# Layer 0 entry reworked: host-transposed input, RMS scale applied after the Q/K/V projections, one shared activation layout

A Trainium2 kernel in Tile, reviewed for correctness before it was run.

## The reference

~~~python
import jax, jax.numpy as jnp
from jax import lax
import numpy as np
D_MODEL = 1024
BATCH = 1
SEQ = 256
DEPTH = 2
MIX_WIDTH = D_MODEL // 2
RET_HEADS = 4
RET_V_DIM = MIX_WIDTH // RET_HEADS
RET_QK_DIM = RET_V_DIM // 2
RET_CHUNK = 128
SC_WIDTH = MIX_WIDTH
SC_KERNEL = 3
CF_WIDTH = MIX_WIDTH
CF_KERNEL = 31
N_BRANCH = 3
D_FF = int(round(8 * D_MODEL / 3 / 256)) * 256
FFN_KERNEL = 3
ROPE_BASE = 10000.0
EPS = 1e-6
IN_SIZES = [RET_HEADS * RET_QK_DIM, RET_HEADS * RET_QK_DIM, MIX_WIDTH, MIX_WIDTH,
            SC_WIDTH, SC_WIDTH, SC_WIDTH, CF_WIDTH, CF_WIDTH, N_BRANCH * D_MODEL]
IN_WIDTH = sum(IN_SIZES)
kernel_name = "hybrid_retention_shortconv_conformer_gated_block"
def rmsnorm(x, g):
    xf = x.astype(jnp.float32)
    y = xf * lax.rsqrt(jnp.mean(xf * xf, axis=-1, keepdims=True) + EPS)
    return (y * g.astype(jnp.float32)).astype(x.dtype)
def layernorm(x, g, b):
    xf = x.astype(jnp.float32)
    mu = jnp.mean(xf, axis=-1, keepdims=True)
    xc = xf - mu
    y = xc * lax.rsqrt(jnp.mean(xc * xc, axis=-1, keepdims=True) + EPS)
    return (y * g.astype(jnp.float32) + b.astype(jnp.float32)).astype(x.dtype)
def causal_dwconv(x, w, b=None):
    K, C = w.shape
    xp = jnp.pad(x, ((0, 0), (K - 1, 0), (0, 0)))
    y = lax.conv_general_dilated(xp, w.astype(x.dtype)[:, None, :], window_strides=(1,),
                                 padding='VALID', dimension_numbers=('NWC', 'WIO', 'NWC'),
                                 feature_group_count=C)
    if b is not None:
        y = y + b.astype(x.dtype)
    return y
def rotary(x, pos):
    half = x.shape[-1] // 2
    inv = ROPE_BASE ** (-jnp.arange(half, dtype=jnp.float32) / half)
    ang = pos.astype(jnp.float32)[:, None] * inv[None, :]
    cos = jnp.cos(ang)[None, :, None, :]
    sin = jnp.sin(ang)[None, :, None, :]
    x1, x2 = x[..., :half], x[..., half:]
    return jnp.concatenate([x1 * cos - x2 * sin, x2 * cos + x1 * sin], axis=-1)
def retention_chunkwise(q, k, v):
    B, S, H, dk = q.shape
    dv = v.shape[-1]
    C = RET_CHUNK
    N = S // C
    gamma = 1.0 - jnp.exp2(-5.0 - jnp.arange(H, dtype=jnp.float32))
    log_g = jnp.log(gamma)
    i = jnp.arange(C, dtype=jnp.float32)
    diff = i[:, None] - i[None, :]
    decay = jnp.where(diff[None] >= 0,
                      jnp.exp(jnp.maximum(diff, 0.0)[None] * log_g[:, None, None]), 0.0)
    zeta = jnp.exp((C - 1.0 - i)[None, :] * log_g[:, None])
    xi = jnp.exp((i + 1.0)[None, :] * log_g[:, None])
    chunk_decay = jnp.exp(C * log_g)
    def chunks(t):
        return t.reshape(B, N, C, H, t.shape[-1]).transpose(0, 3, 1, 2, 4)
    qc, kc, vc = chunks(q), chunks(k), chunks(v)
    scores = jnp.einsum('bhncd,bhnmd->bhncm', qc, kc) * decay[None, :, None]
    o_inner = jnp.einsum('bhncm,bhnme->bhnce', scores, vc)
    kv = jnp.einsum('bhnmd,bhnme->bhnde', kc * zeta[None, :, None, :, None], vc)
    def step(R, kv_n):
        return chunk_decay[None, :, None, None] * R + kv_n, R
    _, R_prev = lax.scan(step, jnp.zeros((B, H, dk, dv), jnp.float32), jnp.moveaxis(kv, 2, 0))
    R_prev = jnp.moveaxis(R_prev, 0, 2)
    o_cross = jnp.einsum('bhncd,bhnde->bhnce', qc, R_prev) * xi[None, :, None, :, None]
    return (o_inner + o_cross).transpose(0, 2, 3, 1, 4).reshape(B, S, H, dv)
def head_groupnorm(o):
    mu = jnp.mean(o, axis=-1, keepdims=True)
    oc = o - mu
    return oc * lax.rsqrt(jnp.mean(oc * oc, axis=-1, keepdims=True) + EPS)
def setup_inputs(seed: int = 0) -> dict:
    key = jax.random.key(seed)
    ks = jax.random.split(key, 20)
    f32 = jnp.float32
    def w(k, shape, fan_in):
        return jax.random.normal(k, shape, f32) * (fan_in ** -0.5)
    def gain(k, shape):
        return 1.0 + 0.02 * jax.random.normal(k, shape, f32)
    def small(k, shape):
        return 0.01 * jax.random.normal(k, shape, f32)
    L = DEPTH
    return {
        "x": jax.random.normal(ks[0], (BATCH, SEQ, D_MODEL), f32),
        "norm_mix_pre": gain(ks[1], (L, D_MODEL)),
        "norm_mix_post": gain(ks[2], (L, D_MODEL)),
        "norm_ffn_pre": gain(ks[3], (L, D_MODEL)),
        "norm_ffn_post": gain(ks[4], (L, D_MODEL)),
        "w_in": w(ks[5], (L, D_MODEL, IN_WIDTH), D_MODEL),
        "w_ret_out": w(ks[6], (L, MIX_WIDTH, D_MODEL), MIX_WIDTH),
        "sc_conv_w": w(ks[7], (L, SC_KERNEL, SC_WIDTH), SC_KERNEL),
        "w_sc_out": w(ks[8], (L, SC_WIDTH, D_MODEL), SC_WIDTH),
        "cf_conv_w": w(ks[9], (L, CF_KERNEL, CF_WIDTH), CF_KERNEL),
        "cf_conv_b": small(ks[10], (L, CF_WIDTH)),
        "cf_ln_g": gain(ks[11], (L, CF_WIDTH)),
        "cf_ln_b": small(ks[12], (L, CF_WIDTH)),
        "w_cf_out": w(ks[13], (L, CF_WIDTH, D_MODEL), CF_WIDTH),
        "w_o": w(ks[14], (L, D_MODEL, D_MODEL), D_MODEL),
        "w_up": w(ks[15], (L, D_MODEL, 2 * D_FF), D_MODEL),
        "ffn_conv_w": w(ks[16], (L, FFN_KERNEL, 2 * D_FF), FFN_KERNEL),
        "w_down": w(ks[17], (L, D_FF, D_MODEL), D_FF),
    }
def reference(x, norm_mix_pre, norm_mix_post, norm_ffn_pre, norm_ffn_post, w_in, w_ret_out,
              sc_conv_w, w_sc_out, cf_conv_w, cf_conv_b, cf_ln_g, cf_ln_b, w_cf_out, w_o,
              w_up, ffn_conv_w, w_down):
    B, S, D = x.shape
    dt = x.dtype
    pos = jnp.arange(S)
    split_idx = [int(c) for c in np.cumsum(IN_SIZES)[:-1]]
    for l in range(DEPTH):
        h = rmsnorm(x, norm_mix_pre[l])
        proj = h @ w_in[l].astype(dt)
        (q, k, v, g_ret, sc_b, sc_c, sc_x, cf_a, cf_b, gate_logits) = jnp.split(proj, split_idx, axis=-1)
        qh = rotary(q.astype(jnp.float32).reshape(B, S, RET_HEADS, RET_QK_DIM), pos)
        kh = rotary(k.astype(jnp.float32).reshape(B, S, RET_HEADS, RET_QK_DIM), pos) * (RET_QK_DIM ** -0.5)
        vh = v.astype(jnp.float32).reshape(B, S, RET_HEADS, RET_V_DIM)
        o = head_groupnorm(retention_chunkwise(qh, kh, vh)).reshape(B, S, MIX_WIDTH).astype(dt)
        y_ret = (jax.nn.silu(g_ret) * o) @ w_ret_out[l].astype(dt)
        u = causal_dwconv(sc_c * sc_x, sc_conv_w[l])
        y_sc = (sc_b * u) @ w_sc_out[l].astype(dt)
        glu = cf_a * jax.nn.sigmoid(cf_b)
        c = causal_dwconv(glu, cf_conv_w[l], cf_conv_b[l])
        c = jax.nn.silu(layernorm(c, cf_ln_g[l], cf_ln_b[l]))
        y_cf = c @ w_cf_out[l].astype(dt)
        gates = jax.nn.sigmoid(gate_logits).reshape(B, S, N_BRANCH, D)
        merged = gates[:, :, 0] * y_ret + gates[:, :, 1] * y_sc + gates[:, :, 2] * y_cf
        x = x + rmsnorm(merged @ w_o[l].astype(dt), norm_mix_post[l])
        h = rmsnorm(x, norm_ffn_pre[l])
        up = causal_dwconv(h @ w_up[l].astype(dt), ffn_conv_w[l])
        gate, val = jnp.split(up, 2, axis=-1)
        f = (jax.nn.silu(gate) * val) @ w_down[l].astype(dt)
        x = x + rmsnorm(f, norm_ffn_post[l])
    return x
_drawn_inputs = setup_inputs
def setup_inputs(seed=0):
    import zlib
    import numpy as np
    out = dict(_drawn_inputs(seed))
    spreads = {}
    factors = {'norm_ffn_post': 3.177, 'cf_conv_b': 2.687, 'cf_ln_b': 8.0, 'cf_ln_g': 3.803}
    for name, (base, spread) in spreads.items():
        noise = np.random.default_rng([zlib.crc32(name.encode()), seed]).standard_normal(out[name].shape)
        drawn = base * np.exp(spread * noise) if base else spread * noise
        out[name] = __import__('jax').numpy.asarray(drawn.astype(out[name].dtype))
    for name, factor in factors.items():
        out[name] = (out[name] * factor).astype(out[name].dtype)
    return out
~~~

## The kernel before

This version passed the check below.

~~~python
from contextlib import ExitStack
import numpy as np
import concourse.bass as bass
import concourse.tile as tile
from concourse import mybir
from concourse._compat import with_exitstack
F32 = mybir.dt.float32
F32R = mybir.dt.float32r
AF = mybir.ActivationFunctionType
ALU = mybir.AluOpType
P = 128
D = 1024
S = 256
NT = S // P
L = 2
MW = 512
H = 4
DK = 64
DV = 128
FF = 2816
KC = 31
KS = 3
EPS = 1e-6
NKT = D // P
NFB = FF // P
NPAIR = FF // 256
UNITS = 142
OFF_V, OFF_G = 512, 1024
OFF_SB, OFF_SC, OFF_SX = 1536, 2048, 2560
OFF_A, OFF_B, OFF_GATE = 3072, 3584, 4096
PW_SC = 0
PW_CF = PW_SC + 4 * KS
PW_CB = PW_CF + 4 * KC
PW_LG = PW_CB + 4
PW_LB = PW_LG + 4
PW_FF = PW_LB + 4
PW = PW_FF + 2 * NFB * KS
C_ID = 0
C_COS = C_ID + P
C_SIN = C_COS + NT * 32
C_DEC = C_SIN + NT * 64
CW = C_DEC + H * S
NB = 9
NRAW = 4
LOOK = 8
NFILL = 2
DLY = 3
WARM = 12
EXT = {77: "a", 79: "b", 81: "a", 1: "a", 3: "b"}
HALF = set(range(74, 88)) | set(range(0, 12))
TR0, TR1, TRF = 5, 0, 7
R1, R2 = 6, 4
BG_CF, BG_SC, BG_BR = 0.5, 1.1, 1.35
LN_PAUSE = 5
class Weights:
    def __init__(self, tc, wpool, rpool, w, ext):
        self.ext = ext
        self.tc, self.nc = tc, tc.nc
        self.wpool, self.rpool, self.w = wpool, rpool, w
        self.n = w.shape[0]
        self.raw, self.hi, self.lo = {}, {}, {}
        self.nd = self.np_ = self.cur = 0
        self.live = []
    def dma(self, upto):
        while self.nd <= min(upto, self.n - 1):
            r = self.rpool.tile([P, 1024], F32, name="raw", tag="raw")
            self.nc.sync.dma_start(out=r, in_=self.w[self.nd])
            self.raw[self.nd] = r
            self.nd += 1
    def pool(self, i):
        if i < UNITS and i < 70:
            return None
        return self.ext.get(i % UNITS)
    def pump(self, upto):
        oldest = self.live[0] if self.live else self.cur
        while self.np_ <= min(upto, self.n - 1):
            i = self.np_
            own = sum(1 for k in range(oldest, i + 1) if self.pool(k) is None)
            if own > NB:
                break
            self.dma(i + NRAW - 1 if i > 3 else i + 1)
            r = self.raw.pop(i)
            ext = self.pool(i)
            if ext is None:
                hi = self.wpool.tile([P, 1024], F32R, name="whi", tag="whi")
                lo = self.wpool.tile([P, 1024], F32R, name="wlo", tag="wlo")
            else:
                hi, lo = [ext[0].tile([P, 1024], F32R, name=n, tag=ext[1]) for n in ("xhi", "xlo")]
            n = 512 if i % UNITS in HALF else 1024
            for c in range(0, 1024, n):
                s = slice(c, c + n)
                self.nc.scalar.activation(out=hi[:, s], in_=r[:, s], func=AF.Copy)
                self.nc.vector.tensor_tensor(out=lo[:, s], in0=r[:, s], in1=hi[:, s].bitcast(F32),
                                             op=ALU.subtract)
            self.hi[i], self.lo[i] = hi, lo
            self.np_ += 1
    def get(self):
        i = self.cur
        self.live.append(i)
        self.cur += 1
        self.pump(i + LOOK)
        return i, self.hi[i], self.lo[i]
    def rel(self, i):
        self.live.remove(i)
        del self.hi[i], self.lo[i]
        self.pump(self.cur - 1 + LOOK)
@with_exitstack
def block_kernel(ctx: ExitStack, tc: tile.TileContext, x, w, gains, par, cst, out):
    nc = tc.nc
    PS = bass.MemoryType.PSUM
    const = ctx.enter_context(tc.tile_pool(name="const", bufs=1))
    rpool = ctx.enter_context(tc.tile_pool(name="rpool", bufs=NRAW))
    wpool = ctx.enter_context(tc.tile_pool(name="wpool", bufs=NB))
    actp = ctx.enter_context(tc.tile_pool(name="actp", bufs=11))
    big = ctx.enter_context(tc.tile_pool(name="big", bufs=7))
    gp = ctx.enter_context(tc.tile_pool(name="gp", bufs=2))
    sp = ctx.enter_context(tc.tile_pool(name="sp", bufs=8))
    tiny = ctx.enter_context(tc.tile_pool(name="tiny", bufs=8))
    mmp = ctx.enter_context(tc.tile_pool(name="mmp", bufs=4, space=PS))
    acp = ctx.enter_context(tc.tile_pool(name="acp", bufs=4, space=PS))
    borrow = {"a": (actp, "act"), "b": (big, "big")}
    W = Weights(tc, wpool, rpool, w, {k: borrow[v] for k, v in EXT.items()})
    def act_t():
        return actp.tile([P, 2, 2, S], F32R, name="act", tag="act")
    def big_t(shape):
        n = int(np.prod(shape))
        t = big.tile([P, 1024], F32, name="big", tag="big")
        v = t[:, :n]
        if len(shape) == 2:
            v = v.rearrange("p (a b) -> p a b", b=shape[1])
        return v
    def sm_t():
        return sp.tile([P, 512], F32, name="sm", tag="sm")
    def tn_t(n=2):
        t = tiny.tile([P, 8], F32, name="tn", tag="tn")
        return t[:, :n]
    def mm_t():
        return mmp.tile([P, 512], F32, name="mm", tag="mm")
    def ac_t():
        return acp.tile([P, 512], F32, name="ac", tag="ac")
    def v2(t):
        return t.rearrange("p (a b) -> p a b", b=S)
    def v4(t):
        return t.rearrange("p (a b) -> p a b", b=P)
    def split(src, hi, lo):
        nc.scalar.activation(out=hi, in_=src, func=AF.Copy)
        nc.vector.tensor_tensor(out=lo, in0=src, in1=hi.bitcast(F32), op=ALU.subtract)
    xs = const.tile([P, NT, D], F32, name="xs")
    cs = const.tile([P, CW], F32, name="cs")
    ps_ = const.tile([P, L * PW], F32, name="par")
    mhalf = const.tile([P, 8], F32, name="mhalf")
    for j in range(2):
        nc.sync.dma_start(out=xs[:, 0, j * 512:(j + 1) * 512], in_=x[0:P, j * 512:(j + 1) * 512])
    def load_gain(l, k):
        g = gp.tile([P, D], F32, name="gain", tag="gain")
        nc.sync.dma_start(out=g, in_=gains[l, k:k + 1, :].broadcast_to([P, D]))
        return g
    nc.sync.dma_start(out=cs[:, :C_COS], in_=cst[:, :C_COS])
    g_pre0 = gp.tile([P, D], F32, name="gain", tag="gain")
    for j in range(2):
        sl = slice(j * 512, (j + 1) * 512)
        nc.sync.dma_start(out=g_pre0[:, sl], in_=gains[0, 0:1, sl].broadcast_to([P, 512]))
    nc.vector.memset(mhalf, -0.5)
    warm = const.tile([P, 512], mybir.dt.bfloat16, name="warm")
    nc.vector.memset(warm, 0.0)
    wps = mm_t()
    for _ in range(WARM):
        nc.tensor.matmul(wps, warm[:, 0:P], warm, start=True, stop=True)
    ident = cs[:, C_ID:C_ID + P]
    cos = [cs[:, C_COS + 32 * t:C_COS + 32 * (t + 1)] for t in range(NT)]
    sin = [cs[:, C_SIN + 64 * t:C_SIN + 64 * (t + 1)].rearrange("p (a b) -> p a b", b=32)
           for t in range(NT)]
    dec = cs[:, C_DEC:C_DEC + H * S].rearrange("p (h n) -> p h n", n=S)
    def preload(func, after):
        nc.scalar.activation(out=tn_t(1), in_=after, func=func)
    def rsq(ss, n=1):
        r = tn_t(n)
        nc.gpsimd.tensor_tensor(out=r, in0=ss, in1=mhalf[:, :n], op=ALU.pow)
        return r
    def sum_sq(src2):
        ss = tn_t(2)
        for j, s in enumerate(src2):
            junk = sp.tile([P, 512], F32, name="junk", tag="junk", bufs=1)
            nc.scalar.activation(out=junk, in_=s, func=AF.Square, scale=1.0 / 32.0,
                                 accum_out=ss[:, j:j + 1])
        s1 = tn_t(1)
        nc.vector.tensor_scalar(out=s1, in0=ss[:, 0:1], scalar1=ss[:, 1:2], scalar2=EPS,
                                op0=ALU.add, op1=ALU.add)
        return s1
    def hb(ap, j):
        return ap[:, j * 512:(j + 1) * 512]
    def new_hT():
        return [actp.tile([P, NT, 2, 2, P], F32R, name="act", tag="act") for _ in range(4)]
    def prenorm(t, gain):
        xt = xs[:, t, :]
        r = rsq(sum_sq([hb(xt, 0), hb(xt, 1)]))
        xg = big_t([D])
        for j in range(2):
            nc.vector.scalar_tensor_tensor(out=hb(xg, j), in0=hb(xt, j), scalar=r,
                                           in1=hb(gain, j), op0=ALU.mult, op1=ALU.mult)
        return xg
    def to_hT(t, xg, hT):
        for b in range(2):
            pt = mm_t()
            for k in range(4):
                nc.tensor.transpose(out=pt[:, k * P:(k + 1) * P],
                                    in_=xg[:, (4 * b + k) * P:(4 * b + k + 1) * P],
                                    identity=ident)
            pv = v4(pt)
            for q in range(2):
                tl = hT[2 * b + q]
                split(pv[:, 2 * q:2 * q + 2, :], tl[:, t, :, 0, :], tl[:, t, :, 1, :])
    def postnorm(t, acc, gain, order=(1, 0)):
        r_src = sum_sq(acc)
        pg = big_t([D])
        for j in order:
            nc.vector.tensor_tensor(out=hb(pg, j), in0=acc[j], in1=hb(gain, j), op=ALU.mult)
        r = rsq(r_src)
        for j in range(2):
            nc.vector.scalar_tensor_tensor(out=hb(xs[:, t, :], j), in0=hb(pg, j), scalar=r,
                                           in1=hb(xs[:, t, :], j), op0=ALU.mult, op1=ALU.add)
    def rhs_h(hT, kt, hl):
        return hT[kt // 2][:, :, kt % 2, hl, :]
    def lhs_h(hT, kt, hl, t):
        return hT[kt // 2][:, t, kt % 2, hl, :]
    def ws_block(hT, o):
        i, wh, wl = W.get()
        o = o.rearrange("p (t n) -> p t n", n=P)
        for kt in range(NKT):
            for hl in range(2):
                nc.tensor.matmul(o, wh[:, kt * P:(kt + 1) * P], rhs_h(hT, kt, hl),
                                 start=(kt == 0 and hl == 0), stop=False)
        for kt in range(NKT):
            nc.tensor.matmul(o, wl[:, kt * P:(kt + 1) * P], rhs_h(hT, kt, 0),
                             start=False, stop=(kt == NKT - 1))
        W.rel(i)
    bgq = []
    def bg(budget):
        while bgq and budget > 0:
            c, f = bgq.pop(0)
            f()
            budget -= c
    pend = [0.0]
    def flush():
        bg(pend[0])
        pend[0] = 0.0
    def ws_pair(hT, budget=0.0):
        pt = mm_t()
        flush()
        ws_block(hT, pt[:, 0:S])
        bg(budget)
        ws_block(hT, pt[:, S:2 * S])
        pend[0] = budget
        return pt
    def y_pair(mid, budget=0.0):
        pt = mm_t()
        flush()
        i, wh, wl = W.get()
        for b in range(2):
            o = pt[:, b * S:(b + 1) * S]
            for kt in range(4):
                m = mid[kt // 2]
                s = slice(kt * 256 + b * P, kt * 256 + (b + 1) * P)
                for hl in range(2):
                    nc.tensor.matmul(o, wh[:, s], m[:, kt % 2, hl, :],
                                     start=(kt == 0 and hl == 0), stop=False)
            for kt in range(4):
                m = mid[kt // 2]
                s = slice(kt * 256 + b * P, kt * 256 + (b + 1) * P)
                nc.tensor.matmul(o, wl[:, s], m[:, kt % 2, 0, :], start=False, stop=(kt == 3))
        W.rel(i)
        pend[0] = budget
        return pt
    def xs_unit(u, hT, acc, t, first, last):
        i, wh, wl = u
        for j in range(2):
            kt = 2 * first_k[i] + j
            s = slice(j * 512, (j + 1) * 512)
            nc.tensor.matmul(acc, lhs_h(hT, kt, 0, t), wh[:, s], start=(first and j == 0), stop=False)
            nc.tensor.matmul(acc, lhs_h(hT, kt, 1, t), wh[:, s], start=False, stop=False)
            nc.tensor.matmul(acc, lhs_h(hT, kt, 0, t), wl[:, s], start=False, stop=(last and j == 1))
    first_k = {}
    def down_unit(u, fl, acc, t, first, last):
        i, wh, wl = u
        lh, ll = fl
        tsl = slice(t * P, (t + 1) * P)
        for j in range(2):
            nc.tensor.matmul(acc[j], lh[:, tsl], hb(wh, j), start=first, stop=False)
        for j in range(2):
            nc.tensor.matmul(acc[j], lh[:, tsl], hb(wl, j), start=False, stop=False)
        for j in range(2):
            nc.tensor.matmul(acc[j], ll[:, tsl], hb(wh, j), start=False, stop=last)
    def down_half(u, fl, acc, t, first, last, j):
        i, wh, wl = u
        lh, ll = fl
        tsl = slice(t * P, (t + 1) * P)
        nc.tensor.matmul(acc[j], lh[:, tsl], hb(wh, j), start=first, stop=False)
        nc.tensor.matmul(acc[j], lh[:, tsl], hb(wl, j), start=False, stop=False)
        nc.tensor.matmul(acc[j], ll[:, tsl], hb(wh, j), start=False, stop=last)
    def layer(l, hT, xg1, g_post, nxt):
        pb = l * PW
        def pp(c):
            return ps_[:, pb + c:pb + c + 1]
        v_s = big_t([NT, 512])
        gs = big_t([NT, 512])
        qkT = big_t([4, S])
        def get_xs(k):
            u = W.get()
            first_k[u[0]] = k
            return u
        def rotary(t, ps):
            a = sm_t()
            b = sm_t()
            r = sm_t()
            pv = ps.rearrange("p (h two d) -> p h two d", two=2, d=32)
            bv = b.rearrange("p (h two d) -> p h two d", two=2, d=32)
            nc.vector.tensor_tensor(out=a.rearrange("p (h d) -> p h d", d=32),
                                    in0=ps.rearrange("p (h d) -> p h d", d=32),
                                    in1=cos[t].unsqueeze(1).broadcast_to([P, 16, 32]), op=ALU.mult)
            for z in range(2):
                nc.vector.tensor_tensor(out=bv[:, :, z, :], in0=pv[:, :, 1 - z, :],
                                        in1=sin[t][:, z:z + 1, :].broadcast_to([P, 8, 32]),
                                        op=ALU.mult)
            nc.vector.tensor_tensor(out=r, in0=a, in1=b, op=ALU.add)
            pt = mm_t()
            for k in range(4):
                nc.tensor.transpose(out=pt[:, k * P:(k + 1) * P], in_=r[:, k * P:(k + 1) * P],
                                    identity=ident)
            nc.scalar.activation(out=qkT[:, :, t * P:(t + 1) * P], in_=v4(pt), func=AF.Copy)
        qa = [ac_t(), ac_t()]
        va = [ac_t(), ac_t()]
        uq = [get_xs(k) for k in range(2)]
        for k in range(2):
            xs_unit(uq[k], hT, qa[0], 0, k == 0, False)
        uq += [get_xs(k) for k in range(2, 4)]
        for k in range(2, 4):
            xs_unit(uq[k], hT, qa[0], 0, False, k == 3)
        uv = [get_xs(k) for k in range(2)]
        for k in range(2):
            if k == TR1:
                to_hT(1, xg1, hT)
            xs_unit(uv[k], hT, va[0], 0, k == 0, False)
        for k in range(4):
            xs_unit(uq[k], hT, qa[1], 1, k == 0, k == 3)
            W.rel(uq[k][0])
        rotary(0, qa[0])
        for k in range(2):
            xs_unit(uv[k], hT, va[1], 1, k == 0, False)
            W.rel(uv[k][0])
        rotary(1, qa[1])
        for k in range(2, 4):
            u = get_xs(k)
            for t in range(NT):
                xs_unit(u, hT, va[t], t, False, k == 3)
            W.rel(u[0])
        for t in range(NT):
            nc.scalar.activation(out=v_s[:, t, :], in_=va[t], func=AF.Copy)
        glu = big_t([4, S])
        cc_t = big_t([4, S])
        def conv_tap(sh, b):
            tap = pp(PW_CF + b * KC + KC - 1 - sh)
            if sh == 0:
                nc.scalar.activation(out=cc_t[:, b, :], in_=glu[:, b, :], func=AF.Identity,
                                     bias=pp(PW_CB + b), scale=tap)
            else:
                nc.vector.scalar_tensor_tensor(out=cc_t[:, b, sh:], in0=glu[:, b, :S - sh],
                                               scalar=tap, in1=cc_t[:, b, sh:], op0=ALU.mult,
                                               op1=ALU.add)
        for j in range(2):
            pbk = ws_pair(hT, BG_CF)
            sg = sm_t()
            nc.scalar.activation(out=sg, in_=pbk, func=AF.Sigmoid)
            pak = ws_pair(hT, BG_CF)
            nc.vector.tensor_tensor(out=glu[:, 2 * j:2 * j + 2, :], in0=v2(pak), in1=v2(sg),
                                    op=ALU.mult)
            if j == 0:
                for sh in range(KC):
                    for b in (0, 1):
                        bgq.append((0.33, lambda sh=sh, b=b: conv_tap(sh, b)))
        rest = list(bgq)
        del bgq[:]
        late = [(0.33, lambda sh=sh, b=b: conv_tap(sh, b)) for sh in range(KC) for b in (2, 3)]
        nr = len(rest) // 2
        for z in range(max(nr, KC)):
            bgq.extend(rest[2 * z:2 * z + 2])
            bgq.extend(late[2 * z:2 * z + 2])
        ga = [ac_t(), ac_t()]
        for k in range(4):
            u = get_xs(k)
            for t in range(NT):
                xs_unit(u, hT, ga[t], t, k == 0, k == 3)
            W.rel(u[0])
            bg(BG_CF)
        for t in range(NT):
            sg = sm_t()
            nc.scalar.activation(out=sg, in_=ga[t], func=AF.Sigmoid)
            nc.vector.tensor_tensor(out=gs[:, t, :], in0=ga[t], in1=sg, op=ALU.mult)
        midr = [act_t() for _ in range(2)]
        s0 = big_t([H, S])
        s1 = v4(sm_t())
        def scores0(par):
            rows = slice(64 * par, 64 * par + 64)
            pv = v2(ac_t())
            for j in range(2):
                nc.tensor.matmul(pv[:, j, :], qkT[rows, 2 + j, 0:P], qkT[rows, j, :],
                                 start=True, stop=True)
            nc.vector.tensor_tensor(out=s0[:, par::2, :], in0=pv, in1=dec[:, par::2, :],
                                    op=ALU.mult)
        def scores1(par):
            rows = slice(64 * par, 64 * par + 64)
            pv = v4(ac_t())
            for j in range(2):
                nc.tensor.matmul(pv[:, j, :], qkT[rows, 2 + j, P:S], qkT[rows, j, P:S],
                                 start=True, stop=True)
            nc.vector.tensor_tensor(out=s1[:, par::2, :], in0=pv[:, 0:2, :],
                                    in1=dec[:, par::2, 0:P], op=ALU.mult)
        ro = {}
        def ret_mm(t):
            pt = ac_t()
            for h in range(H):
                hs = slice(h * P, (h + 1) * P)
                nc.tensor.matmul(pt[:, hs], s0[:, h, t * P:(t + 1) * P], v_s[:, 0, hs],
                                 start=True, stop=(t == 0))
                if t:
                    nc.tensor.matmul(pt[:, hs], s1[:, h, :], v_s[:, 1, hs], start=False, stop=True)
            ro[t] = pt
        def ret_stat(t):
            pt = ro[t]
            st = tiny.tile([P, H, 6], F32, name="bst", tag="bst", bufs=2)
            mv = tiny.tile([P, H, 2], F32, name="bmv", tag="bmv", bufs=2)
            for h in range(H):
                nc.vector.bn_stats(out=st[:, h, :], in_=pt[:, h * P:(h + 1) * P])
            for h in range(H):
                nc.vector.bn_aggr(out=mv[:, h, :], in_=st[:, h, :])
            ve = tn_t(4)
            nc.vector.tensor_scalar(out=ve, in0=mv[:, :, 1], scalar1=EPS, scalar2=None, op0=ALU.add)
            ro[t] = (pt, mv, rsq(ve, 4))
        def ret_norm(t):
            pt, mv, r = ro[t]
            nm = tn_t(4)
            nc.vector.scalar_tensor_tensor(out=nm, in0=mv[:, :, 0], scalar=-1.0, in1=r,
                                           op0=ALU.mult, op1=ALU.mult)
            on = sm_t()
            for h in range(H):
                hs = slice(h * P, (h + 1) * P)
                nc.scalar.activation(out=on[:, hs], in_=pt[:, hs], func=AF.Identity,
                                     bias=nm[:, h:h + 1], scale=r[:, h:h + 1])
            ro[t] = on
        def ret_gate(t):
            mg = sm_t()
            nc.vector.tensor_tensor(out=mg, in0=ro[t], in1=gs[:, t, :], op=ALU.mult)
            ro[t] = mg
        def ret_tr(t):
            pt = ac_t()
            mg = ro[t]
            for k in range(4):
                nc.tensor.transpose(out=pt[:, k * P:(k + 1) * P], in_=mg[:, k * P:(k + 1) * P],
                                    identity=ident)
            pv = v4(pt)
            tsl = slice(t * P, (t + 1) * P)
            for q in range(2):
                split(pv[:, 2 * q:2 * q + 2, :], midr[q][:, :, 0, tsl], midr[q][:, :, 1, tsl])
        rq = [(0.7, scores0, 0), (0.7, scores0, 1), (0.4, scores1, 0), (0.4, scores1, 1), 6,
              (0.1, ret_mm, 0), 3, (0.1, ret_mm, 1), 3, (1.2, ret_stat, 0), 4, (1.2, ret_stat, 1), 4,
              (0.1, ret_norm, 0), (0.1, ret_norm, 1), 6, (0.6, ret_gate, 0), (0.6, ret_gate, 1), R1,
              (0.7, ret_tr, 0), R2, (0.7, ret_tr, 1)]
        mix = []
        for it in rq:
            if isinstance(it, int):
                mix += [bgq.pop(0) for _ in range(min(it, len(bgq)))]
            else:
                mix.append((it[0], lambda it=it: it[1](it[2])))
        rset = [m_ for m_ in mix if m_ not in bgq and m_[0] != 0.33]
        bgq[:0] = mix
        midc = [act_t() for _ in range(2)]
        lnx, lnp = {}, {}
        def ln_tr(t):
            pt = ac_t()
            for b in range(4):
                nc.tensor.transpose(out=pt[:, b * P:(b + 1) * P],
                                    in_=cc_t[:, b, t * P:(t + 1) * P], identity=ident)
            st = tiny.tile([P, 6], F32, name="lst", tag="lst", bufs=2)
            mv = tn_t(2)
            nc.vector.bn_stats(out=st, in_=pt)
            nc.vector.bn_aggr(out=mv, in_=st)
            ve = tn_t(1)
            nc.vector.tensor_scalar(out=ve, in0=mv[:, 1:2], scalar1=EPS, scalar2=None, op0=ALU.add)
            lnx[t] = (pt, mv, rsq(ve))
        def ln_norm(t):
            pt, mv, r = lnx[t]
            nm = tn_t(1)
            nc.vector.scalar_tensor_tensor(out=nm, in0=mv[:, 0:1], scalar=-1.0, in1=r,
                                           op0=ALU.mult, op1=ALU.mult)
            xn = sm_t()
            nc.scalar.activation(out=xn, in_=pt, func=AF.Identity, bias=nm, scale=r)
            lnx[t] = xn
        def ln_back(q):
            pt = ac_t()
            for t in range(NT):
                for b in range(2):
                    nc.tensor.transpose(out=pt[:, b * S + t * P:b * S + (t + 1) * P],
                                        in_=lnx[t][:, (2 * q + b) * P:(2 * q + b + 1) * P],
                                        identity=ident)
            lnp[q] = pt
        def ln_fin(q):
            y = sm_t()
            yv = v2(y)
            for j in range(2):
                b = 2 * q + j
                nc.scalar.activation(out=yv[:, j, :], in_=v2(lnp[q])[:, j, :], func=AF.Identity,
                                     bias=pp(PW_LB + b), scale=pp(PW_LG + b))
            sg = sm_t()
            nc.scalar.activation(out=sg, in_=y, func=AF.Sigmoid)
            m = sm_t()
            nc.vector.tensor_tensor(out=m, in0=y, in1=sg, op=ALU.mult)
            mv = v2(m)
            split(mv, midc[q][:, :, 0, :], midc[q][:, :, 1, :])
        for _ in range(LN_PAUSE):
            bgq.append((9.0, lambda: None))
        for c, f, z in ((1.0, ln_tr, 0), (1.6, ln_tr, 1), (0.7, ln_norm, 0), (2.0, ln_norm, 1),
                        (0.1, ln_back, 0), (2.6, ln_back, 1), (1.3, ln_fin, 0), (1.3, ln_fin, 1)):
            bgq.append((c, lambda f=f, z=z: f(z)))
        mids = [act_t() for _ in range(2)]
        us = []
        for j in range(2):
            pc = ws_pair(hT, BG_SC)
            c_s = sm_t()
            nc.scalar.activation(out=c_s, in_=pc, func=AF.Copy)
            px = ws_pair(hT, BG_SC)
            z_t, u_t = sm_t(), sm_t()
            zv, uv = v2(z_t), v2(u_t)
            nc.vector.tensor_tensor(out=z_t, in0=px, in1=c_s, op=ALU.mult)
            for sh in range(KS):
                for b in range(2):
                    tap = pp(PW_SC + (2 * j + b) * KS + KS - 1 - sh)
                    if sh == 0:
                        nc.scalar.activation(out=uv[:, b, :], in_=zv[:, b, :], func=AF.Identity,
                                             scale=tap)
                    else:
                        nc.vector.scalar_tensor_tensor(out=uv[:, b, sh:], in0=zv[:, b, :S - sh],
                                                       scalar=tap, in1=uv[:, b, sh:],
                                                       op0=ALU.mult, op1=ALU.add)
            us.append(u_t)
        for j in range(2):
            pbk = ws_pair(hT, BG_SC)
            m = sm_t()
            mv = v2(m)
            nc.vector.tensor_tensor(out=m, in0=pbk, in1=us[j], op=ALU.mult)
            split(mv, mids[j][:, :, 0, :], mids[j][:, :, 1, :])
        merged = [big_t([4, S]) for _ in range(2)]
        mT = []
        for br, mid in enumerate((mids, midr, midc)):
            sgs = []
            def gate():
                pg = ws_pair(hT, BG_BR)
                sg = sm_t()
                nc.scalar.activation(out=sg, in_=pg, func=AF.Sigmoid)
                sgs.append(sg)
            if br == 2:
                for cc in range(4):
                    gate()
                bg(1e9)
            if br == 1:
                gate()
                while any(q in rset for q in bgq):
                    bg(0.01)
            for cc in range(4):
                if br == 0 or (br == 1 and cc):
                    gate()
                py = y_pair(mid, BG_BR)
                sg = sgs[cc]
                mg = merged[cc // 2][:, 2 * (cc % 2):2 * (cc % 2) + 2, :]
                if br == 0:
                    nc.vector.tensor_tensor(out=mg, in0=v2(py), in1=v2(sg), op=ALU.mult)
                    continue
                pr = sm_t()
                nc.vector.tensor_tensor(out=pr, in0=py, in1=sg, op=ALU.mult)
                nc.vector.tensor_tensor(out=mg, in0=mg, in1=v2(pr), op=ALU.add)
                if br == 2:
                    m = act_t()
                    split(mg, m[:, :, 0, :], m[:, :, 1, :])
                    mT.append(m)
        preload(AF.Silu, merged[1][:, 3, 0:1])
        g_fpre = load_gain(l, 2)
        acc = [[ac_t(), ac_t()] for _ in range(NT)]
        held = []
        for kt in range(NKT):
            u = W.get()
            fl = (mT[kt // 2][:, kt % 2, 0, :], mT[kt // 2][:, kt % 2, 1, :])
            down_unit(u, fl, acc[0], 0, kt == 0, kt == NKT - 1)
            if kt < 2:
                down_unit(u, fl, acc[1], 1, kt == 0, False)
                W.rel(u[0])
            else:
                held.append((kt, u, fl))
        hT2 = new_hT()
        postnorm(0, acc[0], g_post)
        xg = prenorm(0, g_fpre)
        for n, (kt, u, fl) in enumerate(held):
            if n == TR0:
                to_hT(0, xg, hT2)
            down_unit(u, fl, acc[1], 1, False, kt == NKT - 1)
            W.rel(u[0])
        postnorm(1, acc[1], g_post)
        xg = prenorm(1, g_fpre)
        g_fpost = load_gain(l, 3)
        ft = {}
        def conv3(ps, dst, blk):
            pv, dv = v2(ps), v2(dst)
            for b in range(2):
                nc.scalar.activation(out=dv[:, b, :], in_=pv[:, b, :], func=AF.Identity,
                                     scale=pp(PW_FF + (blk + b) * KS + 2))
            for sh in (1, 2):
                for b in range(2):
                    nc.vector.scalar_tensor_tensor(
                        out=dv[:, b, sh:], in0=pv[:, b, :S - sh],
                        scalar=pp(PW_FF + (blk + b) * KS + 2 - sh), in1=dv[:, b, sh:],
                        op0=ALU.mult, op1=ALU.add)
        last_f = [None]
        def up(i, pg=None, pv=None):
            pg = ws_pair(hT2) if pg is None else pg
            ga = sm_t()
            conv3(pg, ga, 2 * i)
            gsl = sm_t()
            nc.scalar.activation(out=gsl, in_=ga, func=AF.Silu)
            pv = ws_pair(hT2) if pv is None else pv
            va = sm_t()
            conv3(pv, va, NFB + 2 * i)
            f = sm_t()
            nc.vector.tensor_tensor(out=f, in0=gsl, in1=va, op=ALU.mult)
            last_f[0] = f[:, 0:1]
            m = act_t()
            split(v2(f), m[:, :, 0, :], m[:, :, 1, :])
            ft[i] = m
        def down(i, ts_):
            res = []
            for b in range(2):
                u = W.get()
                fl = (ft[i][:, b, 0, :], ft[i][:, b, 1, :])
                for t in ts_:
                    down_unit(u, fl, acc[t], t, i == 0 and b == 0, i == NPAIR - 1 and b == 1)
                if len(ts_) == NT:
                    W.rel(u[0])
                else:
                    res.append((u, fl, i == NPAIR - 1 and b == 1))
            return res
        fu, fo = [], {}
        def fill(i, t):
            a = ac_t()
            for k in range(4):
                if t == 0 and 4 * i + k == TRF:
                    to_hT(1, xg, hT2)
                xs_unit(fu[4 * i + k], hT2, a, t, k == 0, k == 3)
                if t == NT - 1:
                    W.rel(fu[4 * i + k][0])
            o = sm_t()
            nc.scalar.activation(out=o, in_=a, func=AF.Copy)
            fo[i, t] = o
        for i in range(NFILL):
            fu += [get_xs(k) for k in range(4)]
            fill(i, 0)
        for i in range(NFILL):
            fill(i, 1)
        def fill_tr(i):
            pgv = [mm_t(), mm_t()]
            for t in range(NT):
                for b in range(4):
                    nc.tensor.transpose(
                        out=pgv[b // 2][:, (b % 2) * S + t * P:(b % 2) * S + (t + 1) * P],
                        in_=fo[i, t][:, b * P:(b + 1) * P], identity=ident)
            return pgv
        up(0, *fill_tr(0))
        g2 = ws_pair(hT2)
        up(1, *fill_tr(1))
        acc = [[ac_t(), ac_t()] for _ in range(NT)]
        for i in range(NFILL, NPAIR):
            up(i, *((g2,) if i == NFILL else ()))
            if i >= DLY:
                down(i - DLY, (0, 1))
        if nxt:
            preload(AF.Sigmoid, last_f[0])
        g_n = load_gain(l + 1, 0) if nxt else None
        held = []
        for i in range(NPAIR - DLY, NPAIR):
            held += down(i, (0,))
        hTn = new_hT() if nxt else None
        xg = None
        postnorm(0, acc[0], g_fpost)
        if nxt:
            xg = prenorm(0, g_n)
        if not nxt:
            nc.sync.dma_start(out=out[0:P, :], in_=xs[:, 0, :])
        if nxt:
            for n, (u, fl, last) in enumerate(held):
                if n == TR0:
                    to_hT(0, xg, hTn)
                down_unit(u, fl, acc[1], 1, False, last)
                W.rel(u[0])
            postnorm(1, acc[1], g_fpost)
            xg = prenorm(1, g_n)
        else:
            for j in range(2):
                for u, fl, last in held:
                    down_half(u, fl, acc[1], 1, False, last, j)
            postnorm(1, acc[1], g_fpost, (0, 1))
            for j in range(2):
                nc.sync.dma_start(out=out[P:S, j * 512:(j + 1) * 512], in_=hb(xs[:, 1, :], j))
        return hTn, xg
    hT = new_hT()
    xg = prenorm(0, g_pre0)
    to_hT(0, xg, hT)
    W.pump(1)
    nc.sync.dma_start(out=xs[:, 1, :], in_=x[P:S, :])
    W.pump(3)
    xg = prenorm(1, g_pre0)
    nc.sync.dma_start(out=cs[:, C_COS:C_DEC], in_=cst[:, C_COS:C_DEC])
    W.pump(LOOK)
    nc.sync.dma_start(out=cs[:, C_DEC:], in_=cst[:, C_DEC:])
    nc.sync.dma_start(out=ps_, in_=par)
    for l in range(L):
        g_post = load_gain(l, 1)
        hT, xg = layer(l, hT, xg, g_post, l + 1 < L)
def _pack_layer(w_in, w_ret, w_sc, w_cf, w_o, w_up, w_down):
    out = []
    win = w_in.reshape(NKT, P, -1)
    wup = w_up.reshape(NKT, P, -1)
    def xs(src, c0, c1=None):
        c1 = c0 + 256 if c1 is None else c1
        for k in range(4):
            h = src[2 * k:2 * k + 2]
            out.append(np.concatenate([h[:, :, c0:c0 + 256], h[:, :, c1:c1 + 256]], axis=2)
                       .transpose(1, 0, 2).reshape(P, 1024))
    def ws(src, c0):
        for b in range(2):
            c = c0 + b * P
            out.append(src[:, :, c:c + P].transpose(1, 0, 2).reshape(P, 1024))
    xs(win, 0)
    xs(win, OFF_V)
    for j in range(2):
        ws(win, OFF_B + 256 * j)
        ws(win, OFF_A + 256 * j)
    xs(win, OFF_G)
    for j in range(2):
        ws(win, OFF_SC + 256 * j)
        ws(win, OFF_SX + 256 * j)
    for j in range(2):
        ws(win, OFF_SB + 256 * j)
    for br, wy in ((1, w_sc), (0, w_ret), (2, w_cf)):
        wy = wy.reshape(4, P, D)
        if br == 2:
            for cc in range(4):
                ws(win, OFF_GATE + br * D + 256 * cc)
        for cc in range(4):
            if br < 2:
                ws(win, OFF_GATE + br * D + 256 * cc)
            out.append(wy[:, :, 256 * cc:256 * cc + 256].transpose(1, 0, 2).reshape(P, 1024))
    for kt in range(NKT):
        out.append(w_o[kt * P:(kt + 1) * P])
    def down(i):
        for b in range(2):
            r = (2 * i + b) * P
            out.append(w_down[r:r + P])
    for i in range(NPAIR):
        if i < NFILL:
            xs(wup, 256 * i, FF + 256 * i)
        else:
            ws(wup, 256 * i)
            ws(wup, FF + 256 * i)
        if i >= DLY:
            down(i - DLY)
    for i in range(NPAIR - DLY, NPAIR):
        down(i)
    return out
def _chan(a):
    k, c = a.shape
    return a.reshape(k, c // P, P).transpose(2, 1, 0).reshape(P, -1)
def _consts():
    c = np.zeros((P, CW), np.float32)
    inv = (np.float32(10000.0) ** (-np.arange(32, dtype=np.float32) / np.float32(32))).astype(np.float32)
    ang = np.arange(S, dtype=np.float32)[:, None] * inv[None, :]
    co, si = np.cos(ang), np.sin(ang)
    for t in range(NT):
        r = slice(t * P, (t + 1) * P)
        c[:, C_COS + 32 * t:C_COS + 32 * (t + 1)] = co[r]
        c[:, C_SIN + 64 * t:C_SIN + 64 * t + 32] = -si[r]
        c[:, C_SIN + 64 * t + 32:C_SIN + 64 * t + 64] = si[r]
    d = np.arange(S)[None, :] - np.arange(P)[:, None]
    for h in range(H):
        g = 1.0 - 2.0 ** (-5.0 - h)
        c[:, C_DEC + h * S:C_DEC + (h + 1) * S] = np.where(d >= 0, g ** np.maximum(d, 0), 0.0) * DK ** -0.5
    c[:, C_ID:C_ID + P] = np.eye(P)
    return c
def kernel(**inputs):
    import concourse.bacc as bacc
    from concourse.bass_utils import run_bass_kernel_spmd
    a = {k: np.asarray(v) for k, v in inputs.items()}
    units = []
    pars = []
    for l in range(L):
        units += _pack_layer(a["w_in"][l], a["w_ret_out"][l], a["w_sc_out"][l], a["w_cf_out"][l],
                             a["w_o"][l], a["w_up"][l], a["w_down"][l])
        pars += [_chan(a["sc_conv_w"][l]), _chan(a["cf_conv_w"][l]), _chan(a["cf_conv_b"][l][None]),
                 _chan(a["cf_ln_g"][l][None]), _chan(a["cf_ln_b"][l][None]),
                 _chan(a["ffn_conv_w"][l])]
    arrays = {
        "x_dram": np.ascontiguousarray(a["x"].reshape(S, D)),
        "w_dram": np.ascontiguousarray(np.stack(units)),
        "gain_dram": np.ascontiguousarray(np.stack(
            [a["norm_mix_pre"], a["norm_mix_post"], a["norm_ffn_pre"], a["norm_ffn_post"]], axis=1)),
        "par_dram": np.ascontiguousarray(np.concatenate(pars, axis=1)),
        "cst_dram": _consts(),
    }
    nc = bacc.Bacc("TRN2", target_bir_lowering=False, num_devices=1)
    args = [nc.dram_tensor(n, v.shape, F32, kind="ExternalInput").ap() for n, v in arrays.items()]
    o = nc.dram_tensor("out_dram", (S, D), F32, kind="ExternalOutput").ap()
    with tile.TileContext(nc) as tc:
        block_kernel(tc, *args, o)
    r = run_bass_kernel_spmd(nc, [arrays], core_ids=[0])
    return np.asarray(r.results[0]["out_dram"]).reshape(1, S, D)
~~~

## The change

The start of the kernel should reach its first real matmul sooner. The host supplies x already transposed together with the first pre-norm gain, so layer 0 projects `x*g` straight away and applies the per-token inverse RMS afterwards, inside the rotary step and the V evacuation. Meanwhile the normalized transposed activations for the remaining projections are built from a row-broadcast of the same scale. All transposed activations now share one `[P, 2, 2, S]` layout, and the first four weight loads are halved so that work starts earlier.

~~~diff
--- before.py
+++ after.py
@@ -44,9 +44,9 @@
 NRAW = 4
 LOOK = 8
 NFILL = 2
 DLY = 3
-WARM = 12
+WARM = 10
 EXT = {77: "a", 79: "b", 81: "a", 1: "a", 3: "b"}
 HALF = set(range(74, 88)) | set(range(0, 12))
 TR0, TR1, TRF = 5, 0, 7
 R1, R2 = 6, 4
@@ -63,9 +63,11 @@
         self.live = []
     def dma(self, upto):
         while self.nd <= min(upto, self.n - 1):
             r = self.rpool.tile([P, 1024], F32, name="raw", tag="raw")
-            self.nc.sync.dma_start(out=r, in_=self.w[self.nd])
+            n = 512 if self.nd < 4 else 1024
+            for c in range(0, 1024, n):
+                self.nc.sync.dma_start(out=r[:, c:c + n], in_=self.w[self.nd][:, c:c + n])
             self.raw[self.nd] = r
             self.nd += 1
     def pool(self, i):
         if i < UNITS and i < 70:
@@ -104,9 +106,9 @@
         self.live.remove(i)
         del self.hi[i], self.lo[i]
         self.pump(self.cur - 1 + LOOK)
 @with_exitstack
-def block_kernel(ctx: ExitStack, tc: tile.TileContext, x, w, gains, par, cst, out):
+def block_kernel(ctx: ExitStack, tc: tile.TileContext, x, xt, w, gains, par, cst, out):
     nc = tc.nc
     PS = bass.MemoryType.PSUM
     const = ctx.enter_context(tc.tile_pool(name="const", bufs=1))
     rpool = ctx.enter_context(tc.tile_pool(name="rpool", bufs=NRAW))
@@ -148,20 +150,32 @@
     xs = const.tile([P, NT, D], F32, name="xs")
     cs = const.tile([P, CW], F32, name="cs")
     ps_ = const.tile([P, L * PW], F32, name="par")
     mhalf = const.tile([P, 8], F32, name="mhalf")
-    for j in range(2):
-        nc.sync.dma_start(out=xs[:, 0, j * 512:(j + 1) * 512], in_=x[0:P, j * 512:(j + 1) * 512])
     def load_gain(l, k):
         g = gp.tile([P, D], F32, name="gain", tag="gain")
         nc.sync.dma_start(out=g, in_=gains[l, k:k + 1, :].broadcast_to([P, D]))
         return g
-    nc.sync.dma_start(out=cs[:, :C_COS], in_=cst[:, :C_COS])
-    g_pre0 = gp.tile([P, D], F32, name="gain", tag="gain")
-    for j in range(2):
-        sl = slice(j * 512, (j + 1) * 512)
-        nc.sync.dma_start(out=g_pre0[:, sl], in_=gains[0, 0:1, sl].broadcast_to([P, 512]))
+    gT = const.tile([P, NKT], F32, name="gT")
+    xT = [big_t([4, S]) for _ in range(2)]
+    hT0 = [act_t() for _ in range(4)]
+    def load_xT(q):
+        a = xT[q // 2][:, 2 * (q % 2):2 * (q % 2) + 2, :]
+        nc.sync.dma_start(out=a, in_=xt[:, NKT + 512 * q:NKT + 512 * (q + 1)].rearrange("p (a b) -> p a b", b=S))
+    def split_xT(q):
+        for j in range(2):
+            kt = 2 * q + j
+            src = xT[kt // 4][:, kt % 4, :]
+            hi, lo = hT0[q][:, j, 0, :], hT0[q][:, j, 1, :]
+            nc.scalar.activation(out=hi, in_=src, func=AF.Identity, scale=gT[:, kt:kt + 1])
+            nc.vector.scalar_tensor_tensor(out=lo, in0=src, scalar=gT[:, kt:kt + 1],
+                                           in1=hi.bitcast(F32), op0=ALU.mult, op1=ALU.subtract)
+    load_xT(0)
+    nc.sync.dma_start(out=gT, in_=xt[:, 0:NKT])
+    W.dma(0)
     nc.vector.memset(mhalf, -0.5)
+    ones = const.tile([P, P], F32, name="ones")
+    nc.vector.memset(ones, 1.0)
     warm = const.tile([P, 512], mybir.dt.bfloat16, name="warm")
     nc.vector.memset(warm, 0.0)
     wps = mm_t()
     for _ in range(WARM):
@@ -189,9 +203,9 @@
         return s1
     def hb(ap, j):
         return ap[:, j * 512:(j + 1) * 512]
     def new_hT():
-        return [actp.tile([P, NT, 2, 2, P], F32R, name="act", tag="act") for _ in range(4)]
+        return [act_t() for _ in range(4)]
     def prenorm(t, gain):
         xt = xs[:, t, :]
         r = rsq(sum_sq([hb(xt, 0), hb(xt, 1)]))
         xg = big_t([D])
@@ -208,9 +222,10 @@
                                     identity=ident)
             pv = v4(pt)
             for q in range(2):
                 tl = hT[2 * b + q]
-                split(pv[:, 2 * q:2 * q + 2, :], tl[:, t, :, 0, :], tl[:, t, :, 1, :])
+                c = slice(t * P, (t + 1) * P)
+                split(pv[:, 2 * q:2 * q + 2, :], tl[:, :, 0, c], tl[:, :, 1, c])
     def postnorm(t, acc, gain, order=(1, 0)):
         r_src = sum_sq(acc)
         pg = big_t([D])
         for j in order:
@@ -218,15 +233,14 @@
         r = rsq(r_src)
         for j in range(2):
             nc.vector.scalar_tensor_tensor(out=hb(xs[:, t, :], j), in0=hb(pg, j), scalar=r,
                                            in1=hb(xs[:, t, :], j), op0=ALU.mult, op1=ALU.add)
-    def rhs_h(hT, kt, hl):
-        return hT[kt // 2][:, :, kt % 2, hl, :]
-    def lhs_h(hT, kt, hl, t):
-        return hT[kt // 2][:, t, kt % 2, hl, :]
+    def rhs_h(m, kt, hl):
+        return m[kt // 2][:, kt % 2, hl, :]
+    def lhs_h(m, kt, hl, t):
+        return m[kt // 2][:, kt % 2, hl, t * P:(t + 1) * P]
     def ws_block(hT, o):
         i, wh, wl = W.get()
-        o = o.rearrange("p (t n) -> p t n", n=P)
         for kt in range(NKT):
             for hl in range(2):
                 nc.tensor.matmul(o, wh[:, kt * P:(kt + 1) * P], rhs_h(hT, kt, hl),
                                  start=(kt == 0 and hl == 0), stop=False)
@@ -307,55 +321,90 @@
         def get_xs(k):
             u = W.get()
             first_k[u[0]] = k
             return u
-        def rotary(t, ps):
+        def rotary(t, ps, rs=None):
             a = sm_t()
             b = sm_t()
             r = sm_t()
             pv = ps.rearrange("p (h two d) -> p h two d", two=2, d=32)
             bv = b.rearrange("p (h two d) -> p h two d", two=2, d=32)
-            nc.vector.tensor_tensor(out=a.rearrange("p (h d) -> p h d", d=32),
-                                    in0=ps.rearrange("p (h d) -> p h d", d=32),
-                                    in1=cos[t].unsqueeze(1).broadcast_to([P, 16, 32]), op=ALU.mult)
+            def times(out, in0, in1):
+                if rs is None:
+                    nc.vector.tensor_tensor(out=out, in0=in0, in1=in1, op=ALU.mult)
+                else:
+                    nc.vector.scalar_tensor_tensor(out=out, in0=in0, scalar=rs, in1=in1,
+                                                   op0=ALU.mult, op1=ALU.mult)
+            times(a.rearrange("p (h d) -> p h d", d=32), ps.rearrange("p (h d) -> p h d", d=32),
+                  cos[t].unsqueeze(1).broadcast_to([P, 16, 32]))
             for z in range(2):
-                nc.vector.tensor_tensor(out=bv[:, :, z, :], in0=pv[:, :, 1 - z, :],
-                                        in1=sin[t][:, z:z + 1, :].broadcast_to([P, 8, 32]),
-                                        op=ALU.mult)
+                times(bv[:, :, z, :], pv[:, :, 1 - z, :],
+                      sin[t][:, z:z + 1, :].broadcast_to([P, 8, 32]))
             nc.vector.tensor_tensor(out=r, in0=a, in1=b, op=ALU.add)
             pt = mm_t()
             for k in range(4):
                 nc.tensor.transpose(out=pt[:, k * P:(k + 1) * P], in_=r[:, k * P:(k + 1) * P],
                                     identity=ident)
             nc.scalar.activation(out=qkT[:, :, t * P:(t + 1) * P], in_=v4(pt), func=AF.Copy)
         qa = [ac_t(), ac_t()]
         va = [ac_t(), ac_t()]
-        uq = [get_xs(k) for k in range(2)]
-        for k in range(2):
-            xs_unit(uq[k], hT, qa[0], 0, k == 0, False)
-        uq += [get_xs(k) for k in range(2, 4)]
-        for k in range(2, 4):
-            xs_unit(uq[k], hT, qa[0], 0, False, k == 3)
-        uv = [get_xs(k) for k in range(2)]
-        for k in range(2):
-            if k == TR1:
-                to_hT(1, xg1, hT)
-            xs_unit(uv[k], hT, va[0], 0, k == 0, False)
-        for k in range(4):
-            xs_unit(uq[k], hT, qa[1], 1, k == 0, k == 3)
-            W.rel(uq[k][0])
-        rotary(0, qa[0])
-        for k in range(2):
-            xs_unit(uv[k], hT, va[1], 1, k == 0, False)
-            W.rel(uv[k][0])
-        rotary(1, qa[1])
-        for k in range(2, 4):
-            u = get_xs(k)
+        if l == 0:
+            def both(k, acc):
+                u = get_xs(k)
+                for t in range(NT):
+                    xs_unit(u, hT0, acc[t], t, k == 0, k == 3)
+                W.rel(u[0])
+            for k in range(4):
+                both(k, qa)
+            rs = [rsq(sum_sq([hb(xs[:, t, :], 0), hb(xs[:, t, :], 1)])) for t in range(NT)]
+            both(0, va)
+            both(1, va)
+            rows = mm_t()
             for t in range(NT):
-                xs_unit(u, hT, va[t], t, False, k == 3)
-            W.rel(u[0])
-        for t in range(NT):
-            nc.scalar.activation(out=v_s[:, t, :], in_=va[t], func=AF.Copy)
+                dg = sm_t()[:, 0:P]
+                nc.vector.tensor_scalar(out=dg, in0=ident, scalar1=rs[t], scalar2=None, op0=ALU.mult)
+                nc.tensor.matmul(rows[:, t * P:(t + 1) * P], ones, dg, start=True, stop=True)
+            for q in range(4):
+                xn = sm_t()
+                for j in range(2):
+                    kt = 2 * q + j
+                    nc.vector.scalar_tensor_tensor(out=v2(xn)[:, j, :], in0=xT[kt // 4][:, kt % 4, :],
+                                                   scalar=gT[:, kt:kt + 1], in1=rows[:, 0:S],
+                                                   op0=ALU.mult, op1=ALU.mult)
+                split(v2(xn), hT[q][:, :, 0, :], hT[q][:, :, 1, :])
+            rotary(0, qa[0], rs[0])
+            both(2, va)
+            rotary(1, qa[1], rs[1])
+            both(3, va)
+            for t in range(NT):
+                nc.scalar.activation(out=v_s[:, t, :], in_=va[t], func=AF.Identity, scale=rs[t])
+        else:
+            uq = [get_xs(k) for k in range(2)]
+            for k in range(2):
+                xs_unit(uq[k], hT, qa[0], 0, k == 0, False)
+            uq += [get_xs(k) for k in range(2, 4)]
+            for k in range(2, 4):
+                xs_unit(uq[k], hT, qa[0], 0, False, k == 3)
+            uv = [get_xs(k) for k in range(2)]
+            for k in range(2):
+                if k == TR1:
+                    to_hT(1, xg1, hT)
+                xs_unit(uv[k], hT, va[0], 0, k == 0, False)
+            for k in range(4):
+                xs_unit(uq[k], hT, qa[1], 1, k == 0, k == 3)
+                W.rel(uq[k][0])
+            rotary(0, qa[0])
+            for k in range(2):
+                xs_unit(uv[k], hT, va[1], 1, k == 0, False)
+                W.rel(uv[k][0])
+            rotary(1, qa[1])
+            for k in range(2, 4):
+                u = get_xs(k)
+                for t in range(NT):
+                    xs_unit(u, hT, va[t], t, False, k == 3)
+                W.rel(u[0])
+            for t in range(NT):
+                nc.scalar.activation(out=v_s[:, t, :], in_=va[t], func=AF.Copy)
         glu = big_t([4, S])
         cc_t = big_t([4, S])
         def conv_tap(sh, b):
             tap = pp(PW_CF + b * KC + KC - 1 - sh)
@@ -706,18 +755,20 @@
             for j in range(2):
                 nc.sync.dma_start(out=out[P:S, j * 512:(j + 1) * 512], in_=hb(xs[:, 1, :], j))
         return hTn, xg
     hT = new_hT()
-    xg = prenorm(0, g_pre0)
-    to_hT(0, xg, hT)
-    W.pump(1)
-    nc.sync.dma_start(out=xs[:, 1, :], in_=x[P:S, :])
-    W.pump(3)
-    xg = prenorm(1, g_pre0)
-    nc.sync.dma_start(out=cs[:, C_COS:C_DEC], in_=cst[:, C_COS:C_DEC])
+    for q in range(4):
+        if q:
+            load_xT(q)
+        split_xT(q)
+        W.pump(q)
+    nc.sync.dma_start(out=cs[:, :C_DEC], in_=cst[:, :C_DEC])
+    for t in range(NT):
+        nc.sync.dma_start(out=xs[:, t, :], in_=x[t * P:(t + 1) * P, :])
     W.pump(LOOK)
     nc.sync.dma_start(out=cs[:, C_DEC:], in_=cst[:, C_DEC:])
     nc.sync.dma_start(out=ps_, in_=par)
+    xg = None
     for l in range(L):
         g_post = load_gain(l, 1)
         hT, xg = layer(l, hT, xg, g_post, l + 1 < L)
 def _pack_layer(w_in, w_ret, w_sc, w_cf, w_o, w_up, w_down):
@@ -803,8 +854,11 @@
                  _chan(a["cf_ln_g"][l][None]), _chan(a["cf_ln_b"][l][None]),
                  _chan(a["ffn_conv_w"][l])]
     arrays = {
         "x_dram": np.ascontiguousarray(a["x"].reshape(S, D)),
+        "xt_dram": np.ascontiguousarray(np.concatenate(
+            [a["norm_mix_pre"][0].reshape(NKT, P).T,
+             a["x"].reshape(S, NKT, P).transpose(2, 1, 0).reshape(P, NKT * S)], axis=1)),
         "w_dram": np.ascontiguousarray(np.stack(units)),
         "gain_dram": np.ascontiguousarray(np.stack(
             [a["norm_mix_pre"], a["norm_mix_post"], a["norm_ffn_pre"], a["norm_ffn_post"]], axis=1)),
         "par_dram": np.ascontiguousarray(np.concatenate(pars, axis=1)),
~~~

## The check

The check is the build for the chip, then a run in the instruction-level simulator with its race detector on. The run must end, and the outputs must be finite and agree with the reference within bounds. The ways it can end:

A. it passes
B. a data race: two accesses to the same memory (SBUF, PSUM or DRAM) that nothing orders, a PSUM bank conflict among them
C. a semaphore race: a wait that different increments can meet, or an increment or clear that is not ordered with a wait and can change what the wait sees
D. deadlock or hang: instructions wait on each other for ever, whether the build finds the cycle, the simulator stops, or the run times out
E. NaN or inf turns up in an output or on the way
F. wrong values: finite, but they differ from the reference by more than the check allows
G. a read of memory that was never written or still holds another tile's data, or an access out of bounds
H. the build refuses the kernel: no space, an operand or instruction that the hardware rules do not allow, or a check of the builder such as low-precision accumulation
I. the chip stops the program with an error

## The review, before the run

**Host layout.** `xt[p, 8 + kt*256 + s]` equals `x[s, kt*128 + p]`. `load_xT(q)` brings in kt = 2q and 2q+1 at `xT[q // 2][:, 2*(q%2):...]`, the same place as `xT[kt // 4][:, kt % 4, :]`. `gT[p, kt]` is `g[kt*128 + p]`. The order of `arrays` matches the new `block_kernel` signature.

**New hT layout.** `rhs_h`, `lhs_h`, `to_hT`, `split_xT` and the layer 0 fill all index `[kt//2][:, kt%2, hl, token]`. In `to_hT`, `pv[:, 2q+jj]` is kt = 4b+2q+jj and goes to `hT[2*b+q][:, jj]`. No user of the old `[NT, 2, 2, P]` order remains. `ws_block` now has matching 256-column operands and output.

**Algebra.** The RMS factor is per token, and Q, K and V come out with tokens on partitions. Scaling by `rs[t]` in `times` and in `func=AF.Identity, scale=rs[t]` is therefore exact up to rounding. `sum_sq` gives mean plus EPS, and `rsq` raises it to -0.5. `ones.T @ diag(rs)` puts `rs[n]` in every row, so `rows[:, 0:S]` is the wanted column factor for `xn`. hi and lo come from the same product `x*g`, so the three-term split keeps its accuracy.

**PSUM.** `rows` holds two closed groups in one bank. The second `start=True` clears bits and leaves data alone, as the Trainium skill's PSUM page states, and only the 256 written columns are read. `both` opens two accumulations, but `acc[0]` and `acc[1]` are separate banks. `qa` and `va` take all four `ac` slots and are released before `ga` is written. Each new vector instruction has only one PSUM tensor input.

**Slots.**
- `act`: `hT0` (4) plus `hT` (4) is 8 of 11, and `hT0` is finished after `both(3, va)`, before `midr`, `midc` and `mids` are written. Units below 70 borrow nothing.
- `big`: the two `xT` tiles are last read in the `xn` loop, before `qkT` and `v_s` are first written.
- `tn`: six tiles up to `rs[1]`, of 8. Only the two `rs` tiles stay alive.
- `sm`: `dg`, `xn` and the rotary tiles are short-lived, within 8.
- Weights: `both` holds one live unit, so `own` is at most 9. Unit order q0..q3, v0..v3 matches `_pack_layer`.
- Raw: `W.dma(0)` leads, then `pump(0..3)` loads to unit 4, which reuses unit 0's slot after its split was issued. No wait points forward in program order.

**Initialisation and order.** `gT` and `xT` are loaded before `split_xT`. `cs[:, :C_DEC]`, holding the identity, cosines and sines, and both halves of `xs` are loaded before `layer`. Both raw halves are written before the split reads them. Every access goes through pool tiles, so the framework supplies the semaphores. `xg1` is None only in layer 0, where the branch never uses it.

**Space.** Before the change, SBUF came to about 203–204.5 KiB per partition, depending on padding. `ones` and `gT` add about 0.5–0.65 KiB, against the roughly 208 KiB that the Trainium skill's SBUF page gives as usable. This fits with a few KiB to spare.

**Least trusted place.** The `scalar_tensor_tensor` in `times` now takes views such as `[P, 8, 32]` with a zero-step `in1`. The old code used this instruction only with a single free dimension. These views need two free dimensions (steps 64 and 1, or 0 and 1), and the `[P, 1]` scalar broadcasts over them. Next is the F32R output of the same instruction in `split_xT`; the same dtype was already written by `tensor_tensor` on this engine. PSUM as `in1` in the `xn` step is new too, but it remains a single PSUM input. Nothing found makes any of these illegal.

Chances: A 90%, B 1%, C 0.5%, D 2%, E 0.5%, F 2%, G 1%, H 2.5%, I 0.5%.

Forecast: A

## The result

The version passed the check. It also gave the right result on a Trainium2 chip.

## Which parts matter

Each of these was run through the same check:

- the change without its part at lines 48 to 67 (from `WARM = 12`) of the kernel before: passed the check

## Why

The check passed, so what needs explaining is why a wide rewrite of the layer 0 entry stayed consistent.

**The layout moved everywhere at once.** `new_hT` now returns `act_t()` tiles, and `rhs_h`, `lhs_h` and `to_hT` all index `[kt // 2][:, kt % 2, hl, token]`. `ws_block` dropped its `o.rearrange("p (t n) -> p t n", n=P)`. `to_hT` still serves layer 1 and both FFN entries. Had it kept `tl[:, t, :, 0, :]`, the index would have named five axes of a tile that now has four.

**The delayed scale is applied once on each path.** Q, K and V of layer 0 come from `hT0`, which holds `x*g` without the RMS factor. `times` multiplies Q and K by `rs`, and `func=AF.Identity, scale=rs[t]` does so for V. The other projections read `hT`, which already contains the factor through `rows`. Both late V units use `hT0` even though `hT` is filled before them: `both(2, va)` and `both(3, va)` call `xs_unit(u, hT0, ...)`. Reading `hT` there would have mixed scaled and unscaled terms in one sum. For inputs near unit normal, the RMS of 1024 values varies by about 2% from token to token, so such an error would be finite and modest.

**The split stays complete.** `hi` is the rounded `x*g`, and `lo` is `src * gT` minus that same `hi`, so the rounding of `hi` is recovered. Dropping the gain from the `lo` instruction would have broken it.

**Open sums sit in separate banks.** `both` alternates `acc[0]` and `acc[1]` for each k. Each comes from its own `ac_t()`, and four such tiles fill the four slots. In one shared bank the second start would have made the first sum overwrite its partial result. `rows` does share a bank between two groups, but each is a single matmul with `start=True, stop=True` on its own columns.

**Slots.** In `act`, 4 + 4 + 6 tiles for `hT0`, `hT`, `mids`, `midr` and `midc` make 14 against 11. At least three of them must take slots that earlier tiles held, and the last reader of `hT0`, `both(3, va)`, comes before the first write of any of the six in code order. In `big`, the two `xT` tiles replace the two `xg` tiles of the old entry. With `qkT`, `v_s`, `glu`, `cc_t` and `gs` they make exactly 7. `s0` is the eighth, and by then `xT` has no readers left. Each call of `both` keeps one unit live, so `own` reaches 9, which is `NB`.

**Run with a part left out.** Restoring lines 48 to 67, which puts back `WARM = 12` and the undivided weight load, also passed. The correctness of the rest does not depend on either.

**Not settled.** No run separates the new layout from the delayed scale. The broken variants named above were not run, and the margin to the bounds is not shown.

## On a chip

The result above reports the right output on a Trainium2 chip as well, so the new operand shapes and the PSUM `in1` of the `xn` step worked there. Open are other input values and other PSUM state left by an earlier kernel. By the code, every sum in the new path begins with a start flag, which guards against the latter.

## The review in hindsight

The forecast of A was right. The steps that decided it were the check that every user of the old `[NT, 2, 2, P]` order was gone, and the per-token argument that lets the RMS factor move behind the Q, K and V matmuls.

The place named as least trusted, `scalar_tensor_tensor` on `[P, 8, 32]` views with a zero-step `in1`, turned out to be legal. The doubt was reasonable, since the earlier kernel gave that instruction only one free dimension. The passing run settled it.

The slot argument for `act` compares 8 with 11 and then relies on `hT0` being finished. It could have carried the count on to 14, which shows that reuse does happen. The conclusion is the same.

## What to carry to other kernels

When a normalisation factor is moved behind a matmul, list every consumer of the raw and of the scaled operand and check that each path applies the factor exactly once. When a tile layout changes, find every writer and reader of it, including those in layers that the change does not otherwise touch. When a second set of tiles joins a pool, count to the first tile that must reuse a slot, and check that the old tile's last reader comes before it in code order.
